# A change to a kernel

A Trainium2 kernel in raw Bass. Each change is traced through the code before it is run; then its result is given, and at the end why.

## The inputs

From the reference program:

~~~python
D_MODEL = 1024
BATCH = 1
SEQ = 256
DEPTH = 2
MEM_LEN = 256
HEAD_DIM = 64
POOL_WINDOWS = (2, 4, 8, 16)
POOL_WIDTH = D_MODEL // 4
POOL_GROUP = POOL_WIDTH // len(POOL_WINDOWS)
DSA_HEADS = 8
DSA_WIDTH = DSA_HEADS * HEAD_DIM
DSA_PATTERNS = ((128, 1), (512, 4), (2048, 16))
DSA_BLOCK = 128
MEM_HEADS = 4
MEM_WIDTH = MEM_HEADS * HEAD_DIM
MIX_WIDTH = POOL_WIDTH + DSA_WIDTH + MEM_WIDTH
IN_WIDTH = POOL_WIDTH + 3 * DSA_WIDTH + MEM_WIDTH
SPLITS = (POOL_WIDTH, POOL_WIDTH + DSA_WIDTH, POOL_WIDTH + 2 * DSA_WIDTH, POOL_WIDTH + 3 * DSA_WIDTH)
ROPE_THETA = 500000.0
ROT_DIM = HEAD_DIM // 4
N_EXPERTS = 64
TOP_K = 8
N_GROUPS = 8
TOPK_GROUPS = 4
D_EXPERT = 256
D_SHARED = 256
ROUTED_SCALE = 2.5
MOE_BLOCK = 128
LN_EPS = 1e-5
DEEPNORM_ALPHA = (2 * DEPTH) ** 0.25
DEEPNORM_BETA = (8 * DEPTH) ** -0.25
kernel_name = "hybrid_pool_dilated_mem_moe_deepnorm"
F32 = jnp.float32
_drawn_inputs = setup_inputs
def setup_inputs(seed: int = 0) -> dict:
    key = jax.random.key(seed)
    ks = jax.random.split(key, 20)
    nrm = lambda k, shape, scale: jax.random.normal(k, shape, F32) * scale
    L, D, E = DEPTH, D_MODEL, N_EXPERTS
    return {
        "x": nrm(ks[0], (BATCH, SEQ, D), 1.0),
        "mem": nrm(ks[1], (BATCH, MEM_LEN, D), 1.0),
        "w_in": nrm(ks[2], (L, D, IN_WIDTH), D ** -0.5),
        "w_pool": nrm(ks[3], (L, len(POOL_WINDOWS), POOL_GROUP, POOL_GROUP), POOL_GROUP ** -0.5),
        "pool_scale": 1.0 + nrm(ks[4], (L, POOL_WIDTH), 0.1),
        "w_mem_kv": nrm(ks[5], (L, D, 2 * MEM_WIDTH), D ** -0.5),
        "w_out": nrm(ks[6], (L, MIX_WIDTH, D), MIX_WIDTH ** -0.5 * DEEPNORM_BETA),
        "ln1_g": 1.0 + nrm(ks[7], (L, D), 0.02),
        "ln1_b": nrm(ks[8], (L, D), 0.02),
        "w_router": nrm(ks[9], (L, D, E), D ** -0.5),
        "router_bias": nrm(ks[10], (L, E), 0.01),
        "w_gate": nrm(ks[11], (L, E, D, D_EXPERT), D ** -0.5),
        "w_up": nrm(ks[12], (L, E, D, D_EXPERT), D ** -0.5),
        "w_down": nrm(ks[13], (L, E, D_EXPERT, D), D_EXPERT ** -0.5 * DEEPNORM_BETA),
        "ws_gate": nrm(ks[14], (L, D, D_SHARED), D ** -0.5),
        "ws_up": nrm(ks[15], (L, D, D_SHARED), D ** -0.5),
        "ws_down": nrm(ks[16], (L, D_SHARED, D), D_SHARED ** -0.5 * DEEPNORM_BETA),
        "ln2_g": 1.0 + nrm(ks[17], (L, D), 0.02),
        "ln2_b": nrm(ks[18], (L, D), 0.02),
    }
def setup_inputs(seed=0):
    import zlib
    import numpy as np
    out = dict(_drawn_inputs(seed))
    spreads = {}
    factors = {}
    for name, (base, spread) in spreads.items():
        noise = np.random.default_rng([zlib.crc32(name.encode()), seed]).standard_normal(out[name].shape)
        drawn = base * np.exp(spread * noise) if base else spread * noise
        out[name] = __import__('jax').numpy.asarray(drawn.astype(out[name].dtype))
    for name, factor in factors.items():
        out[name] = (out[name] * factor).astype(out[name].dtype)
    return out
~~~

## The kernel

This version passes the check below. Parts that the changes do not touch are left out, as marked.

~~~python
from contextlib import ExitStack
import numpy as np
import concourse.bass as bass
from concourse import mybir
F32 = mybir.dt.float32
BF16 = mybir.dt.bfloat16
F32R = mybir.dt.float32r
I32 = mybir.dt.int32
ALU = mybir.AluOpType
ACT = mybir.ActivationFunctionType
AX = mybir.AxisListType
P = 128
DEPTH, D, S = 2, 1024, 256
NT = S // P
KD = D // P
# ... lines 16 to 22 left out
E, TOPK, GROUPS, TOP_GROUPS = 64, 8, 8, 4
F = 256
KF = F // P
SLOTS = 32
PAIRS = E // 2
SMALL_W = KD * E + E + 2 * HD + 2
# ... lines 29 to 32 left out
ROUNDS = P // SLOTS
ROUTED_SCALE = 2.5
ALPHA = float((2 * DEPTH) ** 0.25)
EPS = 1e-5
BIG = 1e30
# ... lines 38 to 45 stand in the diff
def constants():
    c = np.zeros((P, NCONST), np.float32)
    def put(name, v):
# ... lines 49 to 57 stand in the diff
    cos, sin = np.ones((P, S)), np.zeros((P, S))
    for h in range(0, P, HD):
        for d in range(ROT):
            cos[h + d] = np.cos(ang[:, d % half])
            sin[h + d] = np.sin(ang[:, d % half]) * (-1 if d < half else 1)
    put("cos", cos)
    put("sin", sin)
    qi, kj = np.arange(S)[:, None], np.arange(S)[None]
    m = np.zeros((S, S))
# ... lines 67 to 69 left out
    m = np.concatenate([m[:P, :P], m[P:]], axis=1)
    put("bias", np.where(m > 0, np.log(np.maximum(m, 1.0)) / SCALE, -BIG))
    s = np.arange(S)
    pool = np.zeros((S, len(WINDOWS), S), np.float32)
    for n, w in enumerate(WINDOWS):
        inside = (qi <= s[None]) & (qi > s[None] - w)
        pool[:, n] = inside / np.minimum(s + 1, w)[None] - (qi == s[None])
    pool = pool.reshape(NT, P, -1).transpose(1, 0, 2).reshape(P, -1)
    bits = np.concatenate([np.where(i < j, 0x3F80, 0), np.full((P, P), 0x3F80)], axis=1).astype(np.uint16)
    return c, bits.view(np.float32), np.ascontiguousarray(pool.astype(np.float32))
# ... lines 80 to 83 left out
def layer_fills(l):
# ... lines 85 to 89 left out
    f += [("raw0", 2), ("raw1", 3), ("raw2", 6), ("raw3", 7), ("v0", 0), ("v1", 1)]
    for c in range(HEAD_PAIRS):
        f += [(f"s{2 * c}", 4), (f"s{2 * c + 1}", 5)]
        f += {0: [("u", 2)], 1: [("qm", 3)], 2: [("pooled", 2)], 3: [("pmix", 3)],
# ... lines 94 to 100 stand in the diff
for _l in range(DEPTH):
    for _name, _b in layer_fills(_l):
        BANK_OF[_name] = _b
        ORDER[_l, _name] = _filled[_b]
        _filled[_b] += 1
CHUNKS = ["kv", "q", "k", "v", "uqm", "wo0", "wo1", "sgu"]
LAST_USE = ["vm", "raw1", "raw3", "v1", "qm", "wo2", "wo3", "sh1"]
# ... lines 108 to 111 left out
def build(nc, x, xt, first, memt, dense, shared_dn, small_w, ln1_g, ln1_b, w_gu, w_dn, ln2_g, ln2_b,
          consts, before_ones, pool_mat, out):
    with ExitStack() as ctx:
        def sb(name, shape, dt=F32):
            return ctx.enter_context(nc.sbuf_tensor(name, shape, dt))
        def sem(name):
            return ctx.enter_context(nc.semaphore(name))
        bank = [ctx.enter_context(nc.psum_tensor(f"bank{i}", [P, 512], F32)) for i in range(8)]
        acc = bank[0:4]
        G, H, Y = bank[4], bank[5], bank[6:8]
        slots = sb("slots", [P, 3, 3 * W_CHUNK])
        xs = sb("xs", [P, NT, D])
# ... lines 124 to 138 left out
        def part(n, dt=F32):
            v = low[:, off[0]:off[0] + n] if off[0] < YS_AT else high[:, off[0] - YS_AT:off[0] - YS_AT + n]
            off[0] += n
            assert off[0] <= YS_AT or off[0] - n >= YS_AT
            assert off[0] <= SCRATCH, off[0]
            return v if dt == F32 else v.bitcast(dt)
# ... lines 145 to 150 left out
        uu = part(NT * 256).rearrange("p (t n) -> p t n", t=NT)
        pooledT = uu.rearrange("p t n -> p (t n)").rearrange("p (c s) -> p c s", s=S)
        raw = part(2 * 512).rearrange("p (b n) -> p b n", b=2)
        off[0] -= 2 * 512
        probs = [part(2 * 3 * P).rearrange("p (h n) -> p h n", h=2) for _ in range(2)]
        probs += [qkT[:, 4 * c:4 * c + 4, :].rearrange("p (h c) s -> p h (c s)", h=2) for c in range(2)]
        pT = part(2 * 512).rearrange("p (h n) -> p h n", h=2)
# ... lines 158 to 162 left out
        xsp = part(NT * 3 * D // 2, BF16).rearrange("p (t s d) -> p t s d", t=NT, s=3)
        xres = part(NT * D).rearrange("p (t d) -> p t d", t=NT)
        off[0] -= NT * D
        hT = part(2 * F)
        w3 = part(NT * E * 3 // 2, BF16).rearrange("p (t e s) -> p t e s", t=NT, s=3)
        off[0] += D - 2 * F - NT * E * 3 // 2
        xg_odd = part(KD * 2 * P)
        off[0] += 2 * D + 2 * P
        hh = part(2 * F).rearrange("p (t n) -> p t n", t=NT)
        sg = part(2 * F).rearrange("p (t n) -> p t n", t=NT)
        sel = part(2 * NT * P // 2, BF16).rearrange("p (b t c) -> p b t c", b=2, t=NT)
        pos = part(NT * E)
        off[0] = NT * 3 * D // 2 + D + KD * 2 * P
        sig = part(NT * E)
        biased = part(NT * E)
        masked = part(NT * E)
        chosen = part(NT * E)
        wts = part(NT * E)
        wres = part(NT * E)
# ... lines 182 to 190 stand in the diff
        assert off[0] <= YS_AT + 2 * D
        counts_i = sb("counts_i", [P, 1], I32)
        sdn = sb("sdn", [P, KF * D])
        xg = [v.rearrange("p (k r e s) -> p k r e s", k=KD, r=2, e=2)
# ... lines 195 to 199 left out
        wr = sw[:, 0:KD * E].rearrange("p (k e) -> p k e", k=KD)
        rb = sw[:, KD * E:KD * E + E]
        wp = sw[:, KD * E + E:KD * E + E + 2 * HD].rearrange("p (j d) -> p j d", j=2)
# ... lines 203 to 205 left out
        def cc(name):
            return cst[:, CONSTS[name][0]:CONSTS[name][1]]
        ident = cc("ident")
# ... lines 209 to 214 left out
        mv = small[:, 32:36].rearrange("p (t n) -> p t n", t=NT)
        rstd = small[:, 36:38]
        stats = small[:, 38:62].rearrange("p (t h n) -> p t h n", t=NT, h=2)
# ... lines 218 to 220 left out
        cntf = small[:, 68:69]
        unread = small[:, 69:70]
        varp = small[:, 70:72]
        full = [sem(f"bank{i}_full") for i in range(8)]
        read = [sem(f"bank{i}_read") for i in range(8)]
# ... lines 226 to 240 left out
        var_rd = sem("var_rd")
# ... lines 242 to 244 left out
        chosen_rd = sem("chosen_rd")
        route_rd = sem("route_rd")
        sd_in = sem("sd_in")
        w3_rd = sem("w3_rd")
        split_hi = sem("split_hi")
        split_rs = sem("split_rs")
        split_rd = sem("split_rd")
        ssilu = sem("ssilu")
# ... lines 253 to 256 left out
        class Pass:
            def __init__(self, tag):
                self.sel_rd = sem(f"{tag}_sel_rd")
                self.g_full = sem(f"{tag}_g_full")
# ... lines 261 to 278 left out
        def stand_alone(eng):
            eng.sem_inc(carried, 1)
# ... lines 281 to 286 left out
        def read_at(l, name):
            return read[BANK_OF[name]], ORDER[l, name] + 2
# ... lines 289 to 323 left out
        def _(sp):
# ... lines 325 to 337 left out
            def norms(l, g_, b_):
                sp.dma_start(lng, g_.rearrange("l (o d) -> l o d", o=1)[l].to_broadcast([P, D])).then_inc(ln_in, 16)
                sp.dma_start(lnb, b_.rearrange("l (o d) -> l o d", o=1)[l].to_broadcast([P, D])).then_inc(ln_in, 16)
# ... lines 341 to 357 left out
            for l in range(DEPTH):
# ... lines 359 to 362 left out
                for i in range(4 if l == 0 else 0):
                    a, z = i * 3 * 512, (i + 1) * 3 * 512
                    sp.dma_start(slots[:, 1, a:z], first[:, a:z]).then_inc(first_in[i], 16)
# ... lines 366 to 386 left out
                if l == 0:
                    sp.dma_start(xs[:], x[0].rearrange("(t p) d -> p t d", p=P)).then_inc(x_in, 16)
# ... lines 389 to 401 left out
                sp.wait_ge(*full_at(l, "wo2"))
                load_dn(main, l, 2, 2)
                sp.wait_ge(*full_at(l, "wo3"))
# ... lines 405 to 407 left out
                sp.wait_ge(*full_at(l, "sh1"))
                load_gu(main, l, 2, 2, (1,))
                run(main, l, l, None)
                with sp.If(count_in[sp.engine, l] > SLOTS):
# ... lines 412 to 415 left out
            for t, a, z in ((0, 0, D), (1, 0, D // 2), (1, D // 2, D)):
# ... lines 417 to 420 left out
                sp.dma_start(out[0, t * P:(t + 1) * P, a:z], xs[:, t, a:z]).then_inc(out_done, 16)
            sp.wait_ge(out_done, 16 * 3)
        @block.tensor
        def _(pe):
            def fill(l, name):
                pe.wait_ge(*free_at(l, name))
                return bank[BANK_OF[name]]
            def filled(l, name, ins):
                ins.then_inc(full[BANK_OF[name]], 1)
# ... lines 430 to 443 stand in the diff
                    stand_alone(pe)
                gb = G[:].bitcast(BF16)
                half = sel[:, q // 2 % 2, :, 64 * (q % 2):64 * (q % 2) + 64]
                for t in range(NT):
                    pe.transpose(gb[64 * t:64 * t + 64, 0:P], half[:, t, :], identb[:])
                for t in range(NT):
                    wq = w3[:, t].rearrange("p (r e) s -> p r (e s)", e=2)
                    m = pe.matmul(G[64 * t:64 * t + 64, 256:262], half[:, t, :], wq[:, q, :],
                                  start=True, stop=True)
                m.then_inc(ps.selT_ps, 1)
            def combine(ps, n, b, half):
                pe.wait_ge(ps.lo_rd, 2 * n + half + 1)
                for s in range(2):
                    for t in range(NT):
                        m = pe.matmul(acc[2 * t + half][:, :], selT[64 * t:64 * t + 64, b, :],
                                      ysp[64 * t:64 * t + 64, s, half * 512:(half + 1) * 512],
                                      start=False, stop=False, skip_group_check=True)
                if half:
                    m.then_inc(ps.comb, 1)
            def shared_turn(l, t):
                o = fill(l, f"shT{t}")
                pe.wait_ge(*read_at(l, f"sh{t}"))
                for kc in range(KF):
                    m = pe.transpose(o[:, kc * P:(kc + 1) * P], hh[:, t, kc::KF], ident)
# ... lines 468 to 474 stand in the diff
                o = fill(l, name)
                for kc in range(KF):
                    m = pe.matmul(o[:, :], shared_hT[:, (2 * t + kc) * P:(2 * t + kc + 1) * P],
                                  wd[:, kc, half * 512:(half + 1) * 512],
                                  start=kc == 0, stop=kc == KF - 1, skip_group_check=True)
                filled(l, name, m)
            def run(ps, l, turn, round_):
                base = turn * PAIRS
# ... lines 483 to 493 stand in the diff
                    filling = B + 1 < BLOCKS
                    fills = first_fill + 4 * B + 4 + 2 * j
                    if j == 0:
                        pe.wait_ge(ps.g_sb, first_fill + 4 * B + (4 if B else 2))
                    pe.wait_ge(ps.w_in[0][g], (turn * USES[g] + use) * 16 + 16)
                    if not first:
# ... lines 500 to 510 left out
                    if filling:
                        if j == 0:
                            pe.wait_ge(ps.sel_rd, first_block + B + 2)
                        for i in range(2):
                            if not first:
                                pe.wait_ge(ps.lo_rd, 2 * n - 1 + i)
# ... lines 517 to 522 stand in the diff
                    m.then_inc(ps.hT_ps, 1)
                    if not first:
                        if filling:
                            combine(ps, n - 1, 1 - b, 0)
# ... lines 527 to 529 left out
                    for half in range(2):
                        if filling:
                            pe.wait_ge(ps.g_sb, fills + half + 1)
                        elif not first:
                            pe.wait_ge(ps.lo_rd, 2 * n - 1 + half)
                        for kc in range(KF):
                            for t in range(NT):
                                for a in range(2):
                                    r0 = 64 * t + 32 * a
                                    m = pe.matmul(Y[half][r0:r0 + 32, :], hT[:, kc * P + 64 * a + 32 * t:kc * P + 64 * a + 32 * t + 32],
                                                  DN[g][:, a, kc, half * 512:(half + 1) * 512],
# ... lines 541 to 545 left out
                pairs_of_pass(base, body, 0, (lambda: load_count(pe, l)) if round_ is None else None)
                for half in range(2):
                    combine(ps, base + PAIRS - 1, 1, half)
            within = ExitStack()
            more_rounds(pe, run)
            for l in range(DEPTH):
# ... lines 552 to 587 left out
                else:
# ... lines 589 to 596 left out
                    for g in range(4):
                        pe.wait_ge(*read_at(l, f"xTa{g}"))
# ... lines 599 to 635 left out
                def pool_tokens():
                    pe.wait_ge(*read_at(l, "u"))
# ... lines 638 to 645 left out
                def pool_channels():
                    pe.wait_ge(*read_at(l, "pooled"))
# ... lines 648 to 655 left out
                def project(i, ks):
                    name, t, half = f"wo{i}", i // 2, i % 2
                    w = W[2 if half == 0 else 0]
                    if not any(j == i for j, _ in begun):
                        chunk_wait(l, 5 + half)
                        fill(l, name)
                    o = bank[BANK_OF[name]]
                    for k in ks:
                        pe.wait_ge(*read_at(l, "pmix" if k < 2 else f"o{k - 2}"))
                        first = not any(j == i for j, _ in begun)
                        begun.add((i, k))
                        m = pe.matmul(o[:, :], mixT[:, k, t * P:(t + 1) * P], w[:, k, :],
                                      start=first, stop=k == KD - 1, skip_group_check=True)
                    if k == KD - 1:
                        filled(l, name, m)
# ... lines 671 to 697 left out
                def outputs(c):
                    o = fill(l, f"o{c}")
                    for h in range(2):
                        pe.wait_ge(*read_at(l, f"pT{2 * c + h}"))
# ... lines 702 to 725 left out
                for name in ("v0", "v1"):
                    pe.wait_ge(*read_at(l, name))
# ... lines 728 to 738 left out
                for name in ("qm", "kmT", "vm") + (() if l else ("kmT1", "vm1")):
                    pe.wait_ge(*read_at(l, name))
# ... lines 741 to 743 left out
                project(0, [2, 3, 4, 5])
                project(1, [2, 3, 4, 5])
                turn_probs(4)
                scores(5)
                project(0, [0, 1])
                project(1, [0, 1])
                outputs(4)
                turn_probs(5)
                project(0, [6])
                project(1, [6])
                outputs(5)
                project(2, [0, 1])
# ... lines 756 to 762 stand in the diff
                        name = f"xTb{2 * t + j}"
                        o = fill(l, name)
                        for kk in range(4):
                            m = pe.transpose(o[:, kk * P:(kk + 1) * P], xs[:, t, 4 * j + kk::KD], ident)
                        filled(l, name, m)
                def router(t):
                    for j in range(2):
                        pe.wait_ge(*read_at(l, f"xTb{2 * t + j}"))
                    o = fill(l, f"logit{t}")
                    for k in range(KD):
                        m = pe.matmul(o[:, 0:E], xT[:, k, t * P:(t + 1) * P], wr[:, k, :],
                                      start=k == 0, stop=k == KD - 1)
                    filled(l, f"logit{t}", m)
                def shared_up(t, ks):
                    if ks[0] == 0:
                        fill(l, f"sh{t}")
                    o = bank[BANK_OF[f"sh{t}"]]
                    for k in ks:
                        m = pe.matmul(o[:, :], xT[:, k, t * P:(t + 1) * P], W[1][:, k, :],
                                      start=k == 0, stop=k == KD - 1)
# ... lines 783 to 798 stand in the diff
                for t in range(NT):
                    pe.matmul(o[:, t * E:(t + 1) * E], beforeb, ch[t], start=True, stop=True)
# ... lines 801 to 812 stand in the diff
        def _(act):
            def copy(out_, in_, **kw):
                return act.activation(out_, in_, ACT.Copy, **kw)
            def take(l, name):
                act.wait_ge(*full_at(l, name))
# ... lines 818 to 823 stand in the diff
                def g_quarter(B, quarter, src):
                    act.wait_ge(ps.g_full, first_fill + 4 * B + quarter + 1)
                    dst = xg[B % 2][:, 2 * quarter:2 * quarter + 2].rearrange("p k r e s -> p (k r e s)")
# ... lines 827 to 832 stand in the diff
                    if q // 2 + 1 < BLOCKS:
                        for f in range(2):
                            g_quarter(q // 2 + 1, 2 * (q % 2) + f, Y[f])
                    act.wait_ge(ps.selT_sb, n + 1)
                    for half in range(2):
                        act.wait_ge(ps.y_full, 2 * n + half + 1)
                        copy(ysp[:, 0, half * 512:(half + 1) * 512], Y[half][:, :], scale=wslot[:, b:b + 1])\
                            .then_inc(ps.hi_rd, 1)
                pairs_of_pass(base, body, 0, (lambda: load_count(act, l)) if round_ is None else None)
# ... lines 842 to 845 left out
            for l in range(DEPTH):
# ... lines 847 to 850 left out
                if l == 0:
                    for j in range(2):
                        name = f"kmT{j or ''}"
                        copy(kmT[:, j, :], take(l, name)[:, 0:S]).then_inc(read[BANK_OF[name]], 1)
                    for t in range(2):
                        name = f"vm{t or ''}"
                        copy(vm[:, t, :], take(l, name)[:, 0:256]).then_inc(read[BANK_OF[name]], 1)
# ... lines 858 to 860 left out
                if l:
                    for g in (0, 1, 2):
                        t, j = g // 2, g % 2
                        copy(xT[:, 4 * j:4 * j + 4, t * P:(t + 1) * P],
                             take(l, f"xTa{g}")[:, :].rearrange("p (k s) -> p k s", k=4)).then_inc(read[BANK_OF[f"xTa{g}"]], 1)
# ... lines 866 to 869 left out
                def exps(c):
                    i = c % 2
                    for h in range(2):
# ... lines 873 to 883 left out
                        m.then_inc(*((exp_rd, 1) if c < DSA_PAIRS else (read[BANK_OF[f"s{u}"]], 1)))
                def turned(c):
# ... lines 886 to 888 left out
                    for h in range(2):
                        name = f"pT{2 * c + h}"
                        s_ = take(l, name)
                        copy(pT[:, h, 0:w], s_[:, 0:w]).then_inc(read[BANK_OF[name]], 1)
                def heads_out(c):
                    name = f"o{c}"
                    copy(mixT[:, 2 + c, :], take(l, name)[:, 0:S]).then_inc(read[BANK_OF[name]], 1)
# ... lines 896 to 917 left out
                def split(t, part):
                    if part == 0:
                        act.wait_ge(*x_at(l, 0, t))
                        copy(xsp[:, t, 0, :], xs[:, t, :]).then_inc(split_hi, 1)
                    else:
                        act.wait_ge(split_rs, 2 * l + t + 1)
                        copy(xsp[:, t, 1, :], xres[:, t, :]).then_inc(split_hi, 1)
                def turned_tile(t):
                    for j in range(2):
                        name = f"xTb{2 * t + j}"
                        copy(xT[:, 4 * j:4 * j + 4, t * P:(t + 1) * P],
                             take(l, name)[:, :].rearrange("p (k s) -> p k s", k=4)).then_inc(read[BANK_OF[name]], 1)
                def exp_logits(t):
                    name = f"logit{t}"
                    act.activation(sig[:, t * E:(t + 1) * E], take(l, name)[:, 0:E], ACT.Exp, scale=-1.0)\
                        .then_inc(read[BANK_OF[name]], 1)
# ... lines 934 to 952 stand in the diff
        def _(dve):
            dve.memset(small[:], 0.0)
            dve.memset(power[:], -0.5).then_inc(power_set, 1)
            for s_ in [*read, x_ready]:
                dve.sem_inc(s_, 1)
            dve.wait_ge(const_in, 32)
            dve.tensor_copy(identb[:], ident).then_inc(setup_done, 1)
            links = [0]
            def link(ins):
                links[0] += 1
                ins.then_inc(dve_link, 1)
                dve.wait_ge(dve_link, links[0])
            def take(l, name):
                dve.wait_ge(*full_at(l, name))
# ... lines 967 to 982 stand in the diff
                v = xs[:, t, :]
                link(dve.scalar_tensor_tensor(v, v, mv[:, t, 0:1], lng, ALU.subtract, ALU.mult))
                if l == DEPTH - 1 and i == 1 and t == NT - 1:
                    for h, done in ((0, half_ready), (1, x_ready)):
                        a, z = h * D // 2, (h + 1) * D // 2
                        dve.scalar_tensor_tensor(v[:, a:z], v[:, a:z], rstd[:, t:t + 1], lnb[:, a:z], ALU.mult, ALU.add)\
                            .then_inc(done, 1)
                else:
                    dve.scalar_tensor_tensor(v, v, rstd[:, t:t + 1], lnb, ALU.mult, ALU.add).then_inc(x_ready, 1)
            def split_residual(l, t):
                dve.wait_ge(split_hi, 4 * l + t + 1)
                dve.tensor_tensor(xres[:, t, :], xs[:, t, :], xsp[:, t, 0, :], ALU.subtract).then_inc(split_rs, 1)
            def split_last(l, t):
                dve.wait_ge(split_hi, 4 * l + 2 + t + 1)
                dve.tensor_tensor(xsp[:, t, 2, :], xres[:, t, :], xsp[:, t, 1, :], ALU.subtract).then_inc(split_rd, 1)
            def weights(l, t):
                def tile(v, n=E):
                    return v[:, t * n:(t + 1) * n]
                chosen_, sig_, wts_, wres_ = map(tile, (chosen, sig, wts, wres))
                link(dve.tensor_tensor_reduce(wts_, chosen_, sig_, 1.0, 0.0, ALU.mult, ALU.add, wsum[:, t:t + 1]))
                link(dve.reciprocal(wrec[:, t:t + 1], wsum[:, t:t + 1]))
                link(dve.tensor_scalar(wts_, wts_, wrec[:, t:t + 1], ROUTED_SCALE, ALU.mult, ALU.mult))
                part3 = [w3[:, t, :, s_] for s_ in range(3)]
                link(dve.tensor_copy(part3[0], wts_))
                link(dve.tensor_tensor(wres_, wts_, part3[0], ALU.subtract))
                link(dve.tensor_copy(part3[1], wres_))
# ... lines 1009 to 1017 stand in the diff
                    dve.tensor_scalar(pos, pos, -float(SLOTS), None, ALU.add).then_inc(ps.pos_rd, 1)
                    dve.wait_ge(ps.pos_rd, round_ + 1)
                slots = cc("slot").unsqueeze(1).to_broadcast([P, 4, SLOTS])
                posv = pos.rearrange("p (t e) -> p t e", t=NT)
                def build_sel(B):
                    for t in range(NT):
                        m = dve.tensor_tensor(sel[:, B % 2, t, :].rearrange("p (e c) -> p e c", e=4), slots,
                                              posv[:, t, 4 * B:4 * B + 4].unsqueeze(2).to_broadcast([P, 4, SLOTS]), ALU.is_equal)
                    m.then_inc(ps.sel_rd, 1)
                def take_selT(n, b):
                    dve.wait_ge(ps.selT_ps, n + 1)
                    dve.tensor_copy(selT[:, b, :], G[:].bitcast(BF16)[:, 0:P])
                    for t in range(NT):
                        for e in range(2):
                            r0 = 64 * t + 32 * e
                            m = dve.tensor_reduce(wslot[r0:r0 + 32, b:b + 1], G[r0:r0 + 32, 256 + 3 * e:259 + 3 * e],
                                                  AX.X, ALU.add)
# ... lines 1035 to 1045 stand in the diff
                    if q % 2 == 0 and q // 2 + 1 < BLOCKS:
                        if not first:
                            dve.wait_ge(ps.selT_ps, n)
                        build_sel(q // 2 + 1)
                    dve.wait_ge(ps.silu_rd, n + 1)
                    dve.tensor_tensor(hh[:, 0, :], sg[:, 0, :], H[:, F:2 * F], ALU.mult).then_inc(ps.h_rd, 1)
                    dve.wait_ge(ps.hT_ps, n + 1)
                    dve.tensor_copy(hT[:, 0:F], H[:, 0:F]).then_inc(ps.hT_sb, 1)
                    dve.wait_ge(ps.selT_sb, n + 1)
                    if not first:
                        dve.wait_ge(ps.lo_rd, 2 * n)
                    for half in range(2):
                        dve.wait_ge(ps.hi_rd, 2 * n + half + 1)
                        dve.scalar_tensor_tensor(ysp[:, 1, half * 512:(half + 1) * 512], Y[half][:, :], wslot[:, b:b + 1],
                                                 ysp[:, 0, half * 512:(half + 1) * 512].bitcast(F32), ALU.mult, ALU.subtract)\
# ... lines 1061 to 1063 left out
                pairs_of_pass(base, body, 0, (lambda: load_count(dve, l)) if round_ is None else None)
                if round_ is not None:
                    dve.wait_ge(ps.comb, base + PAIRS)
            def last_norm(l):
                dve.wait_ge(main.comb, l * PAIRS + PAIRS)
                for t in range(NT):
                    residual_stats(l, 1, t, (f"acc{2 * t}", f"acc{2 * t + 1}"))
# ... lines 1071 to 1074 left out
            for l in range(DEPTH):
                begin(dve, l, within)
                if l:
                    last_norm(l - 1)
                    t, j = 1, 1
                    dve.tensor_copy(xT[:, 4 * j:4 * j + 4, t * P:(t + 1) * P],
                                    take(l, "xTa3")[:, :].rearrange("p (k s) -> p k s", k=4)).then_inc(read[BANK_OF["xTa3"]], 1)
                cos2 = cc("cos").unsqueeze(1).to_broadcast([P, 2, S])
                sin2 = cc("sin").unsqueeze(1).to_broadcast([P, 2, S])
                for i in range(4):
                    dve.wait_ge(*read_at(l, f"raw{i}"))
# ... lines 1086 to 1092 left out
                    dve.tensor_tensor(dst, dst, rt2, ALU.add).then_inc(qk_sb, 1)
                def pool_scaled():
# ... lines 1095 to 1098 left out
                    m.then_inc(read[BANK_OF["pmix"]], 1)
                def maxima(c):
# ... lines 1101 to 1104 left out
                    for h in range(2):
# ... lines 1106 to 1108 left out
                        if c < DSA_PAIRS:
                            for t, a, z in ((0, 0, P), (1, P, 3 * P)):
                                m = dve.tensor_tensor_reduce(prob_of(c)[:, h, a:z], o[:, a:z], cc("bias")[:, a:z], 1.0, -3e38,
                                                             ALU.add, ALU.max, mx_[:, t:t + 1])
                            m.then_inc(read[BANK_OF[f"s{u}"]], 1)
                            dve.wait_ge(*read_at(l, f"s{u}"))
                        else:
                            link(dve.tensor_reduce(mx_, o[:, :].rearrange("p (t s) -> p t s", t=NT), AX.X, ALU.max))
                        dve.tensor_scalar(negm[i][:, 2 * h:2 * h + 2], mx_, -SCALE, None, ALU.mult).then_inc(negm_rd, 1)
                def normalise(c):
                    i = c % 2
                    cuts = ((0, 0, P), (1, P, 3 * P)) if c < DSA_PAIRS else ((0, 0, S), (1, S, 2 * S))
                    for h in range(2):
# ... lines 1122 to 1124 left out
                        else:
                            dve.wait_ge(*read_at(l, f"s{u}"))
                        r_ = rden[i][:, 2 * h:2 * h + 2]
                        link(dve.reciprocal(r_, den[i][:, 2 * h:2 * h + 2]))
                        for t, a, z in cuts:
                            m = dve.tensor_scalar(prob_of(c)[:, h, a:z], prob_of(c)[:, h, a:z], r_[:, t:t + 1], None, ALU.mult)
# ... lines 1131 to 1142 left out
                normalise(4)
                maxima(5)
                normalise(5)
                if l == 0:
# ... lines 1147 to 1158 stand in the diff
                    link(dve.tensor_tensor(biased_, sig_, rb, ALU.add))
                    stand_alone(dve)
                    for j in range(GROUPS):
                        m = dve.max(g8_[:, 8 * j:8 * j + 8], biased_[:, 8 * j:8 * j + 8])
# ... lines 1163 to 1205 stand in the diff
        @block.gpsimd
        def _(pool):
            for l in range(DEPTH):
                for i in range(2):
                    for t in range(NT):
                        n = 4 * l + 2 * i + t + 1
                        pool.wait_ge(var_rd, n)
                        pool.tensor_scalar(varp[:, t:t + 1], mv[:, t, 1:2], EPS, None, ALU.add).then_inc(varp_rd, 1)
                        pool.wait_ge(varp_rd, n)
                        pool.tensor_tensor(rstd[:, t:t + 1], varp[:, t:t + 1], power[:, 0:1], ALU.pow).then_inc(rstd_rd, 1)
def kernel(**inputs):
# ... lines 1217 to 1219 left out
    a = {n: np.asarray(v) for n, v in inputs.items()}
    def by_row(w, parts):
        return w.reshape(DEPTH, P, KD, w.shape[-1])[..., parts].reshape(DEPTH, P, -1)
    w_in, cols = a["w_in"], np.arange(a["w_in"].shape[-1])
# ... lines 1224 to 1226 left out
    chunks += [by_row(w_in, np.concatenate([cols[0:POOL_W], cols[qm0:]]))]
    w_out = a["w_out"].reshape(DEPTH, KD, P, D).transpose(0, 2, 1, 3)
    chunks += [w_out[..., 512 * i:512 * i + 512].reshape(DEPTH, P, -1) for i in range(2)]
    chunks += [by_row(np.concatenate([a["ws_gate"], a["ws_up"]], axis=-1), slice(None))]
    groups = a["w_pool"].reshape(DEPTH, 2, 2, HD, HD).transpose(0, 2, 3, 1, 4).reshape(DEPTH, P, 2 * HD)
    scale = a["pool_scale"].reshape(DEPTH, 2, P).transpose(0, 2, 1)
    bias = np.repeat(a["router_bias"][:, None, :], P, axis=1)
    gate, up = [a[n].reshape(DEPTH * PAIRS, 2, P, KD, F) for n in ("w_gate", "w_up")]
    gate_up = np.stack([gate, up], axis=2).transpose(0, 3, 4, 1, 2, 5).reshape(DEPTH * PAIRS, P, -1)
    down = a["w_down"].reshape(DEPTH * PAIRS, 2, P, KF * D).transpose(0, 2, 1, 3).reshape(DEPTH * PAIRS, P, -1)
    consts, before_ones, pool_mat = constants()
    first = np.concatenate([a["mem"][0].T.reshape(P, 4, 2 * S), chunks[0][0].reshape(P, 4, 2 * 512)], axis=2).reshape(P, -1)
# ... lines 1239 to 1253 left out
~~~

## The check

Each version is built for the chip and then run in the instruction-level simulator with its race detector on. The run must end, and the outputs must be finite and agree with the reference within bounds. A version can fail by a data race, a semaphore race, a deadlock, NaN or inf, wrong values, a read of memory that it has not written, or a refusal by the build. The simulator fills memory that was never written with NaN and refuses most reads of bytes that still belong to an earlier tile.

## Change 1, to the kernel above

~~~diff
--- before.py
+++ after.py
@@ -38,8 +38,7 @@
 GONE = -3e38
 CONSTS = {}
 _at = 0
-for _n, _w in (("ident", P), ("slot", SLOTS), ("tri", GROUPS * GROUPS),
-               ("cos", S), ("sin", S), ("bias", 3 * P)):
+for _n, _w in (("ident", P), ("slot", SLOTS), ("cos", S), ("sin", S), ("bias", 3 * P)):
     CONSTS[_n] = (_at, _at + _w)
     _at += _w
 NCONST = _at
@@ -49,9 +48,7 @@
         c[:, CONSTS[name][0]:CONSTS[name][1]] = v
     i, j = np.arange(P)[:, None], np.arange(P)[None]
     put("ident", i == j)
-    put("slot", np.arange(SLOTS)[None])
-    g = np.arange(GROUPS)
-    put("tri", (g[None, :] < g[:, None]).reshape(1, -1))
+    put("slot", 1 + np.arange(SLOTS)[None])
     half = ROT // 2
     inv = np.float32(500000.0) ** (-np.arange(0, ROT, 2, dtype=np.float32) / np.float32(ROT))
     ang = np.arange(S, dtype=np.float32)[:, None] * inv[None]
@@ -94,7 +91,7 @@
               4: [("wo0", 2), ("wo1", 3)]}.get(c, [])
         f += [(f"pT{2 * c}", 6), (f"pT{2 * c + 1}", 7), (f"o{c}", c % 2 if c < 4 else 0)]
     f += [("wo2", 1), ("xTb0", 6), ("xTb1", 7), ("wo3", 4), ("logit0", 0), ("sh0", 2), ("xTb2", 6), ("xTb3", 7)]
-    f += [("logit1", 1), ("sh1", 3), ("shT0", 6), ("cum", 0), ("shT1", 7)]
+    f += [("logit1", 1), ("sh1", 3), ("shT0", 6), ("cum", 0), ("shT1", 1)]
     return f + [(f"acc{i}", i) for i in range(4)]
 BANK_OF, ORDER = {}, {}
 _filled = [0] * 8
@@ -182,9 +179,7 @@
         chosenb = part(NT * E // 2, BF16)
         g8 = part(NT * GROUPS * 8)
         gs = part(NT * GROUPS)
-        cmp1 = part(GROUPS * GROUPS)
-        cmp2 = part(GROUPS * GROUPS)
-        rank = part(NT * GROUPS)
+        gtop = part(NT * 8)
         gneg = part(NT * GROUPS)
         top = part(NT * 8)
         shared_hT = part(2 * F)
@@ -430,14 +425,16 @@
             def chunk_wait(l, c, halves=(0, 1)):
                 for h in halves:
                     pe.wait_ge(chunk_in[c % 3][h], chunk_count(l, c))
+            def gather_rows(kk, t, quarter, buf, to):
+                for s in range(3):
+                    m = pe.matmul(to[:].rearrange("p (k x t c) -> p k x t c", k=2, x=4, t=NT)[:, kk, :, t, :],
+                                  xsp[:, t, s, 2 * quarter + kk::KD], sel[:, buf, t, :].rearrange("p (x c) -> p x c", x=4),
+                                  start=s == 0, stop=s == 2)
+                return m
             def gather(ps, quarter, buf, to):
                 for kk in range(2):
-                    k = 2 * quarter + kk
                     for t in range(NT):
-                        for s in range(3):
-                            m = pe.matmul(to[:].rearrange("p (k x t c) -> p k x t c", k=2, x=4, t=NT)[:, kk, :, t, :],
-                                          xsp[:, t, s, k::KD], sel[:, buf, t, :].rearrange("p (x c) -> p x c", x=4),
-                                          start=s == 0, stop=s == 2)
+                        m = gather_rows(kk, t, quarter, buf, to)
                 m.then_inc(ps.g_full, 1)
             def turn_sel(ps, q):
                 if ps is not main:
@@ -468,7 +465,7 @@
                 filled(l, f"shT{t}", m)
             def shared_down(l, t, half):
                 pe.wait_ge(*read_at(l, f"shT{t}"))
-                if t == 0 and half == 1:
+                if t == 0 and half == 0:
                     pe.wait_ge(sd_in, 16 * l + 16)
                 wd = sdn[:].rearrange("p (k n) -> p k n", k=KF)
                 name = f"acc{2 * t + half}"
@@ -483,11 +480,18 @@
                 first_block = turn * BLOCKS
                 first_fill = turn * 4 * BLOCKS
                 pe.wait_ge(ps.sel_rd, first_block + 1)
-                for f in range(4):
-                    gather(ps, f, 0, bank[4 + f])
+                for t in range(NT):
+                    if round_ is None:
+                        pe.wait_ge(split_rd, 2 * l + t + 1)
+                    for f in range(4):
+                        for kk in range(2):
+                            m = gather_rows(kk, t, f, 0, bank[4 + f])
+                        if t == NT - 1:
+                            m.then_inc(ps.g_full, 1)
+                if round_ is None:
+                    shared_turn(l, 1)
+                    pe.wait_ge(w3_rd, l + 1)
                 pe.wait_ge(ps.g_sb, first_fill + 1)
-                if round_ is None:
-                    pe.wait_ge(w3_rd, l + 1)
                 turn_sel(ps, 0)
                 def body(n, q, g, b, use, first, last):
                     B, j = q // 2, q % 2
@@ -517,6 +521,9 @@
                             gather(ps, 2 * j + i, (B + 1) % 2, Y[i])
                     elif not first:
                         combine(ps, n - 1, 1 - b, 0)
+                    if first and round_ is None:
+                        for i in range(4):
+                            shared_down(l, i // 2, i % 2)
                     pe.wait_ge(ps.h_rd, n + 1)
                     for kc in range(KF):
                         m = pe.transpose(H[:, kc * P:(kc + 1) * P], hh[:, 0, kc::KF], ident)
@@ -756,7 +763,7 @@
                 project(0, [7])
                 project(1, [7])
                 project(2, [2, 3, 4, 5, 6, 7])
-                project(3, [0, 1, 2, 3, 4, 5])
+                project(3, [0, 1, 2])
                 def turn_tile(t):
                     pe.wait_ge(*x_at(l, 0, t))
                     for j in range(2):
@@ -783,16 +790,15 @@
                     if ks[-1] == KD - 1:
                         filled(l, f"sh{t}", m)
                 turn_tile(0)
-                project(3, [6, 7])
+                project(3, [3, 4, 5, 6, 7])
                 router(0)
                 chunk_wait(l, 7)
-                shared_up(0, [0, 1, 2, 3, 4, 5])
+                shared_up(0, [0, 1, 2, 3])
                 turn_tile(1)
+                shared_up(0, [4, 5])
+                router(1)
                 shared_up(0, [6, 7])
-                router(1)
-                shared_up(1, [0, 1, 2, 3, 4, 5])
-                shared_turn(l, 0)
-                shared_up(1, [6, 7])
+                shared_up(1, [0, 1, 2, 3])
                 o = fill(l, "cum")
                 pe.wait_ge(chosen_rd, 2 * l + 2)
                 ch = [chosenb[:, t * E:(t + 1) * E] for t in range(NT)]
@@ -801,12 +807,8 @@
                 for t in range(NT):
                     m = pe.matmul(o[:, (NT + t) * E:(NT + t + 1) * E], onesb, ch[t], start=True, stop=True)
                 filled(l, "cum", m)
-                shared_down(l, 0, 1)
-                shared_turn(l, 1)
-                shared_down(l, 0, 0)
-                shared_down(l, 1, 0)
-                shared_down(l, 1, 1)
-                pe.wait_ge(split_rd, 2 * l + 2)
+                shared_up(1, [4, 5, 6, 7])
+                shared_turn(l, 0)
                 run(main, l, l, None)
                 branch(pe, l, within)
         @block.scalar
@@ -818,6 +820,9 @@
                 return bank[BANK_OF[name]]
             def evac(l, name, dst):
                 copy(dst, take(l, name)[:, :]).then_inc(read[BANK_OF[name]], 1)
+            def shared_turned(l, t):
+                copy(shared_hT[:, t * F:(t + 1) * F], take(l, f"shT{t}")[:, 0:F])\
+                    .then_inc(read[BANK_OF[f"shT{t}"]], 1)
             def run(ps, l, turn, round_):
                 base = turn * PAIRS
                 first_fill = turn * 4 * BLOCKS
@@ -827,6 +832,8 @@
                     copy(dst, src[:, :]).then_inc(ps.g_sb, 1)
                 for f in range(4):
                     g_quarter(0, f, bank[4 + f])
+                if round_ is None:
+                    shared_turned(l, 1)
                 def body(n, q, g, b, use, first, last):
                     act.wait_ge(ps.h_full, n + 1)
                     act.activation(sg[:, 0, :], H[:, 0:F], ACT.Silu).then_inc(ps.silu_rd, 1)
@@ -934,19 +941,18 @@
                 def shared_silu(t):
                     act.wait_ge(*full_at(l, f"sh{t}"))
                     act.activation(sg[:, t, :], bank[BANK_OF[f"sh{t}"]][:, 0:F], ACT.Silu).then_inc(ssilu, 1)
+                split(0, 0)
+                split(0, 1)
                 turned_tile(0)
-                split(0, 0)
                 exp_logits(0)
                 turned_tile(1)
                 split(1, 0)
                 exp_logits(1)
+                split(1, 1)
                 prepare(ACT.Silu)
-                split(0, 1)
-                for t in range(NT):
-                    shared_silu(t)
-                    copy(shared_hT[:, t * F:(t + 1) * F], take(l, f"shT{t}")[:, 0:F])\
-                        .then_inc(read[BANK_OF[f"shT{t}"]], 1)
-                split(1, 1)
+                shared_silu(0)
+                shared_turned(l, 0)
+                shared_silu(1)
                 run(main, l, l, None)
                 branch(act, l, within)
         @block.vector
@@ -967,16 +973,22 @@
                 return bank[BANK_OF[name]]
             def evac(l, name, dst):
                 dve.tensor_copy(dst, take(l, name)[:, :]).then_inc(read[BANK_OF[name]], 1)
+            def residual_half(l, i, t, h, name):
+                v = xs[:, t, h * 512:(h + 1) * 512]
+                dve.scalar_tensor_tensor(v, v, ALPHA, take(l, name)[:, :], ALU.mult, ALU.add)\
+                    .then_inc(read[BANK_OF[name]], 1)
+            def half_stats(l, t, h, name):
+                dve.wait_ge(*read_at(l, name))
+                return dve.bn_stats(stats[:, t, h, :], xs[:, t, h * 512:(h + 1) * 512])
+            def all_stats(t, m):
+                link(m)
+                dve.bn_aggr(mv[:, t, :], stats[:, t, :, :]).then_inc(var_rd, 1)
             def residual_stats(l, i, t, names):
                 for h in range(2):
-                    v = xs[:, t, h * 512:(h + 1) * 512]
-                    dve.scalar_tensor_tensor(v, v, ALPHA, take(l, names[h])[:, :], ALU.mult, ALU.add)\
-                        .then_inc(read[BANK_OF[names[h]]], 1)
+                    residual_half(l, i, t, h, names[h])
                 for h in range(2):
-                    dve.wait_ge(*read_at(l, names[h]))
-                    m = dve.bn_stats(stats[:, t, h, :], xs[:, t, h * 512:(h + 1) * 512])
-                link(m)
-                dve.bn_aggr(mv[:, t, :], stats[:, t, :, :]).then_inc(var_rd, 1)
+                    m = half_stats(l, t, h, names[h])
+                all_stats(t, m)
             def normalised(l, i, t):
                 dve.wait_ge(rstd_rd, 4 * l + 2 * i + t + 1)
                 dve.wait_ge(ln_in, 64 * l + 32 * i + 32)
@@ -1009,9 +1021,15 @@
                 m = dve.tensor_tensor(part3[2], wres_, part3[1], ALU.subtract)
                 if t == NT - 1:
                     m.then_inc(w3_rd, 1)
+            def expert_outputs(l, t):
+                dve.wait_ge(ssilu, 2 * l + t + 1)
+                name = f"sh{t}"
+                dve.tensor_tensor(hh[:, t, :], sg[:, t, :], take(l, name)[:, F:2 * F], ALU.mult)\
+                    .then_inc(read[BANK_OF[name]], 1)
             def count_slots(l):
-                dve.wait_ge(*read_at(l, "cum"))
+                link(dve.tensor_reduce(cntf, bank[BANK_OF["cum"]][:, NT * E:2 * NT * E], AX.X, ALU.max))
                 dve.tensor_copy(counts_i[:], cntf).then_inc(route_rd, 1)
+                dve.sem_inc(read[BANK_OF["cum"]], 1)
             def run(ps, l, turn, round_):
                 base = turn * PAIRS
                 if round_ is not None:
@@ -1035,11 +1053,10 @@
                     m.then_inc(ps.selT_sb, 1)
                 build_sel(0)
                 if round_ is None:
-                    split_residual(l, 1)
-                    split_last(l, 0)
                     split_last(l, 1)
                     weights(l, 0)
                     weights(l, 1)
+                    expert_outputs(l, 1)
                     count_slots(l)
                 take_selT(base, 0)
                 def body(n, q, g, b, use, first, last):
@@ -1147,12 +1164,15 @@
                     dve.wait_ge(x_in, 16)
                 residual_stats(l, 0, 0, ("wo0", "wo1"))
                 normalised(l, 0, 0)
+                residual_half(l, 0, 1, 0, "wo2")
+                half_stats(l, 1, 0, "wo2")
                 split_residual(l, 0)
+                split_last(l, 0)
                 def choose(t):
                     def tile(v, n=E):
                         return v[:, t * n:(t + 1) * n]
                     sig_, biased_, masked_, chosen_ = map(tile, (sig, biased, masked, chosen))
-                    g8_, gs_, rank_, gneg_ = tile(g8, GROUPS * 8), tile(gs, GROUPS), tile(rank, GROUPS), tile(gneg, GROUPS)
+                    g8_, gs_, gtop_, gneg_ = tile(g8, GROUPS * 8), tile(gs, GROUPS), tile(gtop, 8), tile(gneg, GROUPS)
                     dve.wait_ge(*read_at(l, f"logit{t}"))
                     link(dve.tensor_scalar(sig_, sig_, 1.0, None, ALU.add))
                     link(dve.reciprocal(sig_, sig_))
@@ -1163,43 +1183,30 @@
                     link(m)
                     g8v = g8_.rearrange("p (j k) -> p j k", k=8)
                     link(dve.tensor_tensor(gs_, g8v[:, :, 0], g8v[:, :, 1], ALU.add))
-                    other = gs_.unsqueeze(1).to_broadcast([P, GROUPS, GROUPS])
-                    own = gs_.unsqueeze(2).to_broadcast([P, GROUPS, GROUPS])
-                    c1 = cmp1.rearrange("p (i j) -> p i j", j=GROUPS)
-                    c2 = cmp2.rearrange("p (i j) -> p i j", j=GROUPS)
-                    dve.tensor_tensor(c1, other, own, ALU.is_gt)
-                    link(dve.tensor_tensor(c2, other, own, ALU.is_equal))
-                    link(dve.tensor_tensor(cmp2, cmp2, cc("tri"), ALU.mult))
-                    link(dve.tensor_tensor(cmp1, cmp1, cmp2, ALU.add))
-                    link(dve.tensor_reduce(rank_, c1, AX.X, ALU.add))
-                    link(dve.tensor_scalar(rank_, rank_, float(TOP_GROUPS), None, ALU.is_lt))
-                    link(dve.tensor_scalar(gneg_, rank_, BIG, -BIG, ALU.mult, ALU.add))
-                    if t == 1:
-                        expert_outputs(0)
+                    stand_alone(dve)
+                    link(dve.max(gtop_, gs_))
+                    link(dve.memset(gtop_[:, TOP_GROUPS:], GONE))
+                    stand_alone(dve)
+                    link(dve.match_replace(gneg_, gtop_, gs_, GONE))
+                    link(dve.tensor_scalar(gneg_, gneg_, GONE / 2, -BIG, ALU.is_ge, ALU.mult))
                     b3 = biased_.rearrange("p (j k) -> p j k", k=8)
                     m3 = masked_.rearrange("p (j k) -> p j k", k=8)
-                    link(dve.tensor_tensor(m3, b3, rank_.unsqueeze(2).to_broadcast([P, GROUPS, 8]), ALU.mult))
-                    link(dve.tensor_tensor(m3, m3, gneg_.unsqueeze(2).to_broadcast([P, GROUPS, 8]), ALU.add))
+                    link(dve.tensor_tensor(m3, b3, gneg_.unsqueeze(2).to_broadcast([P, GROUPS, 8]), ALU.add))
                     stand_alone(dve)
                     link(dve.max(tile(top, 8), masked_))
                     stand_alone(dve)
                     link(dve.match_replace(chosen_, tile(top, 8), masked_, GONE))
+                    dve.tensor_scalar(tile(chosenb), chosen_, GONE / 2, None, ALU.is_lt).then_inc(chosen_rd, 1)
                     link(dve.tensor_scalar(chosen_, chosen_, GONE / 2, None, ALU.is_lt))
-                    dve.tensor_copy(tile(chosenb), chosen_).then_inc(chosen_rd, 1)
-                def expert_outputs(t):
-                    dve.wait_ge(ssilu, 2 * l + t + 1)
-                    name = f"sh{t}"
-                    dve.tensor_tensor(hh[:, t, :], sg[:, t, :], take(l, name)[:, F:2 * F], ALU.mult)\
-                        .then_inc(read[BANK_OF[name]], 1)
-                residual_stats(l, 0, 1, ("wo2", "wo3"))
+                residual_half(l, 0, 1, 1, "wo3")
+                all_stats(1, half_stats(l, 1, 1, "wo3"))
                 normalised(l, 0, 1)
                 choose(0)
+                split_residual(l, 1)
                 choose(1)
-                expert_outputs(1)
+                expert_outputs(l, 0)
                 o = take(l, "cum")
                 link(dve.scalar_tensor_tensor(pos, o[:, 0:NT * E], 1.0, chosen, ALU.add, ALU.mult))
-                dve.tensor_reduce(cntf, o[:, NT * E:2 * NT * E], AX.X, ALU.max).then_inc(read[BANK_OF["cum"]], 1)
-                link(dve.tensor_scalar(pos, pos, -1.0, None, ALU.add))
                 run(main, l, l, None)
                 branch(dve, l, within)
             last_norm(DEPTH - 1)
~~~

### Trace

1. The hunks, in order.
- Constants: `tri` goes, and `slot` becomes 1..32.
- `layer_fills`: `shT1` moves from bank 7 to bank 1.
- Parts: `cmp1`, `cmp2` and `rank` go, `gtop` (16 columns) comes.
- PE `gather_rows` is split out of `gather`. The `sd_in` wait moves to half 0.
- PE `run`: the first gathers go t-major with `split_rd` waits per t, followed by `shared_turn(l, 1)` and `w3_rd`. `shared_down` moves into the first body.
- PE main sequence: `project(3)`, `shared_up`, the routers and `shared_turn(l, 0)` are reordered.
- ACT: `shared_turned` is split out. The order of `split` calls changes on `split_hi`.
- DVE: residual and stats helpers are split, `expert_outputs` moves, and `count_slots` does the count reduction and a bare `sem_inc` on `read[0]`.
- DVE main sequence: `split_last(l, 0)` moves before the second tile's norm, group choice uses `max`/`match_replace`, and the `pos` minus one is dropped.

2. Constants and `pos`. Before, pos was `(cum + 1) * chosen - 1`, compared with 0..31. Now it is `(cum + 1) * chosen`, compared with 1..32. Unchosen entries give 0, which matches no slot. Later rounds add -32, so 33..64 become 1..32 and 0 becomes -32. The values agree.

3. Bank order. Bank 1 receives wo2, logit1, shT1, acc1. PE issues `project(2)`, `router(1)`, `shared_turn(l, 1)` in `run`, then `shared_down(l, 0, 1)`. Bank 0 receives logit0, cum, acc0 in that order too. Bank 4's last named fill is wo3, and DVE reads that before `sel_rd` rises. Bank 7's last is xTb3, which `router(1)` waits for.

4. Group choice. `max` on 8 group sums gives them sorted. The last four of `gtop` become GONE, so `match_replace` marks the four largest. `is_ge GONE/2` gives 0 for a top group and 1 for another, and multiplying by -BIG gives 0 or -1e30. Adding that to `biased` masks as wanted. GONE entries in `gtop` match nothing real. Each step is linked, so no same-engine read is stale.

5. Does the `split_hi` count still fit its waits? The ACT lines each add one: `copy(xsp[:, t, 0, :], ...).then_inc(split_hi, 1)` and the part-1 form. The old ACT order was split(0,0), split(1,0), split(0,1), split(1,1), so in layer l the counts 4l+1..4l+4 meant hi0, hi1, mid0, mid1. The DVE waits encode exactly that: `split_residual` waits `4 * l + t + 1`, and `split_last` waits `4 * l + 2 + t + 1`. Neither function is in a changed hunk.

6. The new ACT order is split(0,0), split(0,1), turned_tile(0), exp_logits(0), turned_tile(1), split(1,0), exp_logits(1), split(1,1). The counts now mean hi0, mid0, hi1, mid1. For l = 0, `split_residual(0, 1)` waits 2, which mid0 meets without hi1. `split_last(0, 0)` waits 3, which only split(1,0) can bring.

7. Layer 0 is followed by hand.
- DVE: `residual_stats` and `normalised(l, 0, 0)` raise `x_ready` for tile 0. `residual_half` and `half_stats` on wo2 need only project(2). `split_residual(l, 0)` waits `split_hi` 1.
- ACT: split(0,0) waits `x_at(l, 0, 0)` and brings 1. DVE then writes xres[0] and raises `split_rs` to 1. ACT split(0,1) waits `split_rs` 1 and brings 2.
- DVE next issues `split_last(l, 0)` and waits `split_hi` >= 3.
- ACT does turned_tile(0) and exp_logits(0), since PE can turn tile 0 and run `router(0)`. Then turned_tile(1) takes xTb2.
- PE: `turn_tile(1)` begins with `pe.wait_ge(*x_at(l, 0, 1))`, so xTb2 is not filled before tile 1 is normalised.

8. Who normalises tile 1? `normalised(l, 0, 1)` on DVE does, ending in `.then_inc(x_ready, 1)`. It stands after `residual_half(l, 0, 1, 1, "wo3")` and `all_stats`, all later in DVE's stream than `split_last(l, 0)`. Even without turned_tile(1), split(1,0) itself waits `x_at(l, 0, 1)`. The circle is: DVE waits for count 3, count 3 needs split(1,0), that needs tile 1's `x_ready`, and that is queued behind the DVE wait. The body of `x_at` is left out, but its use for tile (l, 0, 1) and the `x_ready` increment fix its meaning. Other adders to `split_hi`: none are printed, and the passing counts of four per layer leave no room for one.

9. Remaining places. The bare `dve.sem_inc(read[BANK_OF["cum"]], 1)` follows a linked `tensor_reduce`, and the `pos` read is linked earlier, so both reads have completed before it.

10. Bank 6 before the first gathers: `shared_turn(l, 0)` fills shT0 there and ACT's `shared_turned(l, 0)` reads it. PE then waits only `sel_rd` and `split_rd` 2l+1 before `gather_rows(..., bank[6])` with `start=True`. `sel_rd` comes from `build_sel(0)`, which depends on `expert_outputs(l, 0)` and cum, not on ACT's copy of shT0. The old code had `shared_down` waiting `read_at` for both shT fills before `run`. So this is an unordered write against a read, but it lies after the point where DVE has already stopped. The Trainium skill page "PSUM — Partial Sum Buffer" asks for such accesses to be guarded by bank.

11. The `split_residual(l, 1)` wait of 2 from step 6 does not by itself expose hi1. `choose(0)` orders it only after logit0, so it could read xsp[1] early. It too lies beyond the stop.

12. Forecast. Three faults stand: the stop of steps 7 and 8, the bank 6 overlap, and the early `split_residual(l, 1)`. The first is met in layer 0 on every schedule, before either of the others can be issued. The run should halt with DVE at `split_hi` >= 3 while the value is 2, ACT waiting for xTb2, and PE waiting for tile 1.

Verdict before the run: it deadlocks (chance of passing: 2 in 100).

### Result

The version deadlocked.

~~~text
DeadlockException: Deadlock detected!
simulate(): machine quiescent with 33 timeline(s) still parked — deadlock:
  core 0 I-15900: parked on SemWait { wait: SyncWait { sync_type: semaphore, id: 106, ant_name: Some("bank6_full"), wait_mode: sem_ge_imm, wait_value: Some(10), wait_reg: None }, receive_overhead_ns: 8 }
  core 0 I-18637: parked on SemWait { wait: SyncWait { sync_type: semaphore, id: 145, ant_name: Some("split_hi"), wait_mode: sem_ge_imm, wait_value: Some(3), wait_reg: None }, receive_overhead_ns: 7 }
[cut]
~~~

## Trying a fix

Steps 6 to 8 found it: the parked `split_hi` wait for 3 is `split_last(0, 0)`, which needs mid0, now count 2; the `bank6_full` wait for 10 is likely ACT at xTb2. Both waits must follow hi0, mid0, hi1, mid1. Steps 10 and 11 hold and are mended too.

~~~diff
--- before.py
+++ after.py
@@ -810,4 +810,5 @@
                 shared_up(1, [4, 5, 6, 7])
                 shared_turn(l, 0)
+                pe.wait_ge(*read_at(l, "shT0"))
                 run(main, l, l, None)
                 branch(pe, l, within)
@@ -1003,8 +1004,8 @@
                     dve.scalar_tensor_tensor(v, v, rstd[:, t:t + 1], lnb, ALU.mult, ALU.add).then_inc(x_ready, 1)
             def split_residual(l, t):
-                dve.wait_ge(split_hi, 4 * l + t + 1)
+                dve.wait_ge(split_hi, 4 * l + 2 * t + 1)
                 dve.tensor_tensor(xres[:, t, :], xs[:, t, :], xsp[:, t, 0, :], ALU.subtract).then_inc(split_rs, 1)
             def split_last(l, t):
-                dve.wait_ge(split_hi, 4 * l + 2 + t + 1)
+                dve.wait_ge(split_hi, 4 * l + 2 * t + 2)
                 dve.tensor_tensor(xsp[:, t, 2, :], xres[:, t, :], xsp[:, t, 1, :], ALU.subtract).then_inc(split_rd, 1)
             def weights(l, t):
~~~

Counts 4l+1 to 4l+4 now match ACT's order, so DVE passes `split_last(l, 0)` before tile 1 is normalised and `split_residual(l, 1)` needs hi1. The new PE wait puts the first gather into bank 6 after ACT's copy; ACT reaches that copy without needing a gather, so no circle forms. What remains is aliasing in left-out lines: ACT writes `xsp` earlier than before, and `shared_hT` lives into the first body. That risk looks moderate. Chance of passing: 77 in 100.

The patched version passed the check.

The run confirms the three changed waits, in two hunks, together, though not on a chip; none was tested alone, so the bank 6 wait and tile 1's corrected residual wait are not proven singly. The new counts cure the stop without undoing the reordering. The try was wrong that step 11 holds for change 1 as written: there `split_last(l, 0)` waits for `4 * l + 3`, which is hi1, earlier in DVE's own stream than `split_residual(l, 1)`. The early read becomes possible only when that wait is lowered to `4 * l + 2`, so the residual wait has to be recounted with it. The `shT0` wait orders slightly more than needed: it also holds the first gathers into banks 4 and 5. It could stand in `run`, before `f == 2` of `t == 0`. The aliasing guessed at in left-out lines caused no failure.

## Why change 1 failed

Each engine's in-order stream stops at an unmet wait, and a count names a copy only by the order of the increments: this comes from the code and the runs. Before the change, ACT's order matched the counts, `split_last` stood in `run` after tile 1's norm, and `shared_down` waited for ACT's read of `shT0` before `run`. A chip would hang too: the Trainium skill's page "Debugging Trainium Hangs" lists unsatisfiable semaphore waits as a cause.

The trace in hindsight. Steps 6 to 8 decided it, and they hold. Step 8 rested on the left-out body of `x_at` and on no increment of `split_hi` being hidden; the parked wait and the pass with recounted waits support both. Step 11 is false, and so is the count of three faults in step 12: DVE can reach `split_residual(l, 1)` only after its own `split_last(l, 0)` has seen count `4 * l + 3`, so hi1 is written by then. The failing run stopped before the bank 6 overlap of step 10, so it does not settle that one. The patched version closes it with `pe.wait_ge(*read_at(l, "shT0"))` before `run`; its pass does not show that the overlap would have failed alone. Making tile 1's residual wait 3 in layer 0 keeps the order on hi1 that the lowered `split_last` wait no longer gives.

To carry over. When a change reorders increments of a counting semaphore, recompute every wait value on it, including those in unchanged functions, and check that the needed increment is not queued behind the waiter's own later work.
